# Transformer layer with HGRN and sparse-attention branches, gated mixing and layer norm

A Trainium2 kernel in Tile, and a series of changes to it. Each change is traced through the code, then its result is given.

The kernel projects 512 tokens with float32r high and low splits, runs a chunked HGRN recurrence and a compressed-plus-causal attention on the results, mixes the two through gates, and ends with an output projection and a layer norm. Python generators (`hgrn`, `cmp_kv`, `attn_scores` and others) are interleaved with the projection matmuls by `_Weave`, which advances them one tick every few contraction steps. Working tiles come from the `t2` pool with 67 slots of 512 fp32 columns; most projection weights stream through `strm`, and four PSUM pools of two slots each hold matmul outputs. Matmuls, transposes and DMA starts are kept in program order, and Tile orders the remaining work by the tiles that each instruction reads and writes.

## The inputs

The reference program's inputs, by name, type and shape:

~~~text
x: float32 [1, 512, 1024]
w_in: float32 [1, 1024, 5912]
b_in: float32 [1, 5912]
pe_cmp_k: float32 [1, 32, 64]
w_cmp_k1: float32 [1, 2048, 128]
w_cmp_k2: float32 [1, 128, 64]
pe_cmp_v: float32 [1, 32, 64]
w_cmp_v1: float32 [1, 2048, 128]
w_cmp_v2: float32 [1, 128, 64]
hgrn_lb_logits: float32 [2, 512]
hgrn_norm_g: float32 [1, 512]
w_branch_a: float32 [1, 512, 1024]
w_branch_b: float32 [1, 512, 1024]
w_out: float32 [1, 1024, 1024]
ln_g: float32 [1, 1024]
ln_b: float32 [1, 1024]
~~~

## The kernel

This version passes the check below.

~~~python
from contextlib import ExitStack
import numpy as np
import concourse.bass as bass
import concourse.tile as tile
from concourse import mybir
from concourse._compat import with_exitstack
F32 = mybir.dt.float32
F32R = mybir.dt.float32r
I32 = mybir.dt.int32
AF = mybir.ActivationFunctionType
ALU = mybir.AluOpType
AX = mybir.AxisListType
S = 512
DM = 1024
P = 128
KT = DM // P
NEG = -1.0e30
ALPHA = 2.0 ** 0.25
EPS = 1e-5
C_Q, C_KV, C_G, C_ZA, C_QB, C_F, C_I, C_ZB, C_GA, C_GB = (
    0, 512, 1280, 1304, 1816, 2328, 2840, 3352, 3864, 4888)
C_END = 5912
_COLS = {"kcmp": C_KV, "vcmp": C_KV + 128, "kslc": C_KV + 256, "v0": C_KV + 384,
         "kwin": C_KV + 512, "v1": C_KV + 640}
for _n, _c, _k in (("qb", C_QB, 4), ("q", C_Q, 4), ("zb", C_ZB, 4), ("za", C_ZA, 4),
                   ("ga", C_GA, 8), ("gb", C_GB, 8)):
    _COLS.update({"%s%d" % (_n, _i): _c + 128 * _i for _i in range(_k)})
SEQ = "kcmp vcmp kslc kwin q0 q1 v zb0 q2 zb1 q3 zb2 zb3 za0 za1 za2 za3".split()
M_TILES = ("qb0 qb1 qb2 qb3 " + " ".join(SEQ).replace(" v ", " v0 v1 ") + " "
           "ga0 gb0 ga1 gb1 ga2 gb2 ga3 gb3 ga4 gb4 ga5 gb5 ga6 gb6 ga7 gb7").split()
M_INDEX = {n: i for i, n in enumerate(M_TILES)}
NB = 4 + len(M_TILES)
NV, PV = 256 + 24, 320
BRANCH = [("b", 0), ("b", 2), ("a", 0), ("b", 4), ("a", 2), ("b", 6), ("a", 4), ("a", 6)]
def _columns(name):
    c = np.arange(_COLS[name], _COLS[name] + 128)
    if name[0] == "q" and name[1] != "b" or name[:2] == "za":
        c = _COLS[name[:-1] + "0"] + 64 * int(name[-1]) + np.r_[0:64, 256:320]
    return c
O_LB = NB
O_NG = O_LB + 8
O_PEK = O_NG + 4
O_PEV = O_PEK + 16
O_END = O_PEV + 16
K_ID, K_TRI, K_CM, K_RV, K_SM, K_COS, K_SIN, K_MASK, K_END = (
    0, 128, 256, 384, 388, 900, 1412, 1924, 2436)
D = dict(h0=8, h2=4, h3=6, h4=2, h5=8, h6=5, n0=3, n1=2, n2=10, c0=1, c1=6, c2=7, c3=7,
         r0=5, p0=5, p1=13, a0=1, a1=3, a2=1, a3=1, a4=1, a5=1, s0=14, s1=21, s2=0, s3=2)
class _Weave:
    def __init__(self):
        self.now, self.runs = 0, []
    def start(self, chain, delay=0):
        self.runs.append([chain, self.now + delay])
    def tick(self):
        for run in list(self.runs):
            if run[1] <= self.now:
                wait = next(run[0], None)
                if wait is None:
                    self.runs.remove(run)
                else:
                    run[1] = self.now + wait
        self.now += 1
    def drain(self):
        while self.runs:
            self.tick()
@with_exitstack
def layer_kernel(ctx: ExitStack, tc: tile.TileContext, xT, xn, w0, wi, wf, wv, small, brow, consts,
                 w1, w2, wbr, wout, lng, lnb, out):
    nc = tc.nc
    V, A, G = nc.vector, nc.scalar, nc.gpsimd
    class T:
        @staticmethod
        def matmul(*a, **k):
            return tc.keep_in_program_order(nc.tensor.matmul(*a, **k))
        @staticmethod
        def transpose(*a, **k):
            return tc.keep_in_program_order(nc.tensor.transpose(*a, **k))
    def dma(o, i):
        tc.keep_in_program_order(nc.sync.dma_start(o, i))
    cst = ctx.enter_context(tc.tile_pool(name="cst", bufs=1))
    strm = ctx.enter_context(tc.tile_pool(name="strm", bufs=3))
    t2 = ctx.enter_context(tc.tile_pool(name="t2", bufs=67))
    sm = ctx.enter_context(tc.tile_pool(name="sm", bufs=8))
    pa = ctx.enter_context(tc.tile_pool(name="pa", bufs=2, space=bass.MemoryType.PSUM))
    pss = ctx.enter_context(tc.tile_pool(name="pss", bufs=2, space=bass.MemoryType.PSUM))
    pst = ctx.enter_context(tc.tile_pool(name="pst", bufs=2, space=bass.MemoryType.PSUM))
    pso = ctx.enter_context(tc.tile_pool(name="pso", bufs=2, space=bass.MemoryType.PSUM))
    def T2(n=512, dt=F32):
        return t2.tile([P, n], dt, name="t2", tag="t2")
    def SM(n, name):
        return sm.tile([P, n], F32, name="sm_" + name, tag="sm")
    def PA():
        return pa.tile([P, 512], F32, name="pa", tag="pa")
    def PS():
        return pss.tile([P, 512], F32, name="pss", tag="pss")
    def PT():
        return pst.tile([P, 512], F32, name="pst", tag="pst")
    def PO():
        return pso.tile([P, 512], F32, name="pso", tag="pso")
    def dma_act(o, i):
        tc.keep_in_program_order(A.dma_start(o, i))
    def act_set(name):
        return tc.keep_in_program_order(A.preload_act_table_set(name)).ins
    def split2(src, dst_hi, dst_lo):
        A.copy(dst_hi, src)
        V.tensor_tensor(dst_lo, src, dst_hi.bitcast(F32), ALU.subtract)
    first = T2(), T2()
    halves = slice(0, 256), slice(256, 512)
    for n in halves:
        dma(first[0][:, n], xT[:, 0, n])
        dma_act(first[1][:, n], w0[0][:, n])
    act_set("sigmoid_and_others")
    zero = T2(128)
    V.memset(zero, 0.0)
    warm = PO()
    for _ in range(7):
        T.matmul(warm[:, 0:128], zero, zero, start=True, stop=True)
    sml = cst.tile([P, O_END], F32, name="sml")
    con = cst.tile([P, K_SM], F32, name="con")
    xh, xl = [], []
    fps = [PO(), PO(), PS(), PS()]
    for kt in range(KT):
        xr, wr = first if kt == 0 else (T2(), T2())
        if kt:
            dma(xr, xT[:, kt])
            dma(wr, w0[kt])
        if kt == 4:
            dma(sml, small)
        h, l, wh, wl = T2(dt=F32R), T2(dt=F32R), T2(dt=F32R), T2(dt=F32R)
        xh.append(h)
        xl.append(l)
        if kt == 0:
            for n in halves:
                A.copy(h[:, n], xr[:, n])
                tc.keep_in_program_order(V.tensor_copy(wh[:, n], wr[:, n]))
                tc.keep_in_program_order(V.tensor_tensor(l[:, n], xr[:, n], h[:, n].bitcast(F32), ALU.subtract))
                tc.keep_in_program_order(V.tensor_tensor(wl[:, n], wr[:, n], wh[:, n].bitcast(F32), ALU.subtract))
            for i, j in ((0, 0), (1, 0), (0, 1), (1, 1)):
                for a, b in ((wh, h), (wh, l), (wl, h)):
                    for m in (2 * j, 2 * j + 1):
                        T.matmul(fps[m][:, halves[i]], a[:, 128 * m:128 * m + 128], b[:, halves[i]],
                                 start=i == 0 and a is wh and b is h, stop=False)
            continue
        A.copy(h, xr)
        V.tensor_copy(wh, wr)
        V.tensor_tensor(l, xr, h.bitcast(F32), ALU.subtract)
        V.tensor_tensor(wl, wr, wh.bitcast(F32), ALU.subtract)
        for a, b in ((wh, h), (wh, l), (wl, h)):
            for m in range(4):
                T.matmul(fps[m], a[:, 128 * m:128 * m + 128], b, start=False,
                         stop=kt == KT - 1 and a is wl)
    order = M_TILES + ["br%s%d" % b for b in BRANCH]
    raws, parts = {}, {}
    def load(i):
        if i < len(order) and i not in raws:
            raws[i] = strm.tile([P, 1024], F32, name="wraw", tag="wraw")
            dma(raws[i], wf[i] if i < len(M_TILES) else wbr[i - len(M_TILES)])
    def split(i):
        if i < len(order) and i not in parts:
            hi = strm.tile([P, 1024], F32R, name="whi", tag="whi")
            lo = strm.tile([P, 1024], F32R, name="wlo", tag="wlo")
            split2(raws[i], hi, lo)
            parts[i] = hi, lo
    for i in range(3):
        load(i)
    smask, cosT, sinT, amask = [T2() for _ in range(4)]
    dma(con, consts[:, 0:K_SM])
    for i, t in enumerate((smask, cosT, sinT, amask)):
        dma(t, consts[:, K_SM + 512 * i:K_SM + 512 * i + 512])
    ident = con[:, K_ID:K_ID + 128]
    tri = con[:, K_TRI:K_TRI + 128].bitcast(I32)
    cmask = con[:, K_CM:K_CM + 128].rearrange("p (i n) -> p i n", n=32)
    rvalid = con[:, K_RV:K_RV + 4]
    def bias(m):
        return sml[:, m:m + 1]
    ones = cst.tile([P, 32], F32, name="ones")
    G.memset(ones, 1.0 / 128.0)
    hbias = cst.tile([P, NB], F32, name="hbias")
    epst = cst.tile([P, 1], F32, name="epst")
    G.memset(epst, EPS)
    V.tensor_scalar(hbias, sml[:, 0:NB], 0.5, None, ALU.mult)
    attn_sb = [T2() for _ in range(4)]
    for t in attn_sb:
        G.memset(t, 0.0)
    kcB = cst.tile([P, 64], F32, name="kcB")
    vv = cst.tile([P, 4, 2, 256], F32R, name="vv")
    asum = cst.tile([P, 4, 512], F32, name="asum")
    vcB = cst.tile([P, 4, 128], F32, name="vcB")
    G.memset(kcB, 0.0)
    G.memset(vcB, 0.0)
    split(0)
    sig_f = []
    for m in range(4):
        s = T2()
        A.activation(s, fps[m], AF.Sigmoid, bias=bias(m))
        sig_f.append(s)
    split(1)
    weave = _Weave()
    def proj(name):
        i = M_INDEX[name]
        load(i + 3)
        split(i + 2)
        hi, lo = parts[i]
        ps = PA()
        for kt in range(KT):
            if kt % 2 == 0:
                weave.tick()
            c = slice(128 * kt, 128 * kt + 128)
            T.matmul(ps, hi[:, c], xh[kt], start=kt == 0, stop=False)
            T.matmul(ps, hi[:, c], xl[kt], start=False, stop=False)
            T.matmul(ps, lo[:, c], xh[kt], start=False, stop=kt == KT - 1)
        return ps, 4 + i
    def proj_i(tt):
        c = slice(128 * tt, 128 * tt + 128)
        ps = PA()
        for kt in range(KT):
            if kt % 2 == 0:
                weave.tick()
            T.matmul(ps, xh[kt][:, c], wis[kt][0], start=kt == 0, stop=False)
            T.matmul(ps, xh[kt][:, c], wis[kt][1], start=False, stop=False)
            T.matmul(ps, xl[kt][:, c], wis[kt][0], start=False, stop=kt == KT - 1)
        v = T2()
        tc.keep_in_program_order(V.tensor_tensor(v, ps, bri, ALU.add))
        vi.append(v)
    vtail = []
    def split_vtail():
        for k in range(2):
            raw, hi, lo = T2(NV), T2(NV, F32R), T2(NV, F32R)
            dma(raw, wv[k])
            split2(raw, hi, lo)
            vtail.append((hi, lo))
    def proj_v():
        i = M_INDEX["v0"]
        load(i + 3)
        split(i + 2)
        load(i + 4)
        for tt in range(4):
            c = slice(128 * tt, 128 * tt + 128)
            ps = PA()
            for kt in range(KT):
                if kt % 4 == 0:
                    weave.tick()
                if kt < 6:
                    n = slice(PV * (kt % 3), PV * (kt % 3) + NV)
                    hi, lo = (t[:, n] for t in parts[i + kt // 3])
                else:
                    hi, lo = vtail[kt - 6]
                T.matmul(ps[:, 0:NV], xh[kt][:, c], hi, start=kt == 0, stop=False)
                T.matmul(ps[:, 0:NV], xh[kt][:, c], lo, start=False, stop=False)
                T.matmul(ps[:, 0:NV], xl[kt][:, c], hi, start=False, stop=kt == KT - 1)
            v = T2(NV)
            tc.keep_in_program_order(V.tensor_tensor(v, ps[:, 0:NV], brv, ALU.add))
            vd = vv[:, tt].rearrange("p b (g c) -> p b g c", c=64)
            v4 = v[:, 0:256].rearrange("p (b g c) -> p b g c", b=2, c=64)
            split2(v4, vd[:, :, 0:4:3], vd[:, :, 1:3])
            G.tensor_copy(gat[:, tt], v[:, 256:NV])
            vts.append(vv[:, tt])
        gates()
        split(i + 3)
    def silu_tile(name):
        ps, m = proj(name)
        s, dst = T2(), T2()
        A.activation(s, ps, AF.Sigmoid, bias=bias(m))
        V.scalar_tensor_tensor(dst, ps, bias(m), s, ALU.add, ALU.mult)
        return dst
    def evac(name):
        ps, m = proj(name)
        r = T2()
        A.activation(r, ps, AF.Identity, bias=bias(m))
        return r
    def chunks(ap):
        return ap.rearrange("p (t c s) -> p t c s", c=2, s=64)
    def transpose4(src, n=4):
        ps = PT()
        for j in range(n):
            T.transpose(ps[:, 128 * j:128 * j + 128], src[:, 128 * j:128 * j + 128], ident)
        return ps
    lbt = cst.tile([P, 8], F32, name="lbt")
    lb, oml = lbt[:, 0:4], lbt[:, 4:8]
    def lower_bounds():
        l0, l1 = sml[:, O_LB:O_LB + 4], sml[:, O_LB + 4:O_LB + 8]
        lmx, lex = SM(4, "lmx"), SM(8, "lex")
        V.tensor_tensor(lmx, l0, l1, ALU.max)
        V.tensor_tensor(lex[:, 0:4], l0, lmx, ALU.subtract)
        V.tensor_tensor(lex[:, 4:8], l1, lmx, ALU.subtract)
        A.activation(lex, lex, AF.Exp)
        V.tensor_tensor(lmx, lex[:, 0:4], lex[:, 4:8], ALU.add)
        V.reciprocal(lmx, lmx)
        V.tensor_tensor(lb, lex[:, 0:4], lmx, ALU.mult)
        V.tensor_scalar(oml, lb, -1.0, 1.0, ALU.mult, ALU.add)
    ob = [None] * 4
    klf, osq, exps, zs = {}, {}, [], {}
    ngh = cst.tile([P, 4], F32, name="ngh")
    V.tensor_scalar(ngh, sml[:, O_NG:O_NG + 4], 0.5, None, ALU.mult)
    def hgrn(h):
        k, lf = klf[h]
        b = T2()
        V.tensor_tensor_scan(b, smask, lf, 0.0, ALU.mult, ALU.add)
        bc, kc, qc = chunks(b), chunks(k), chunks(qs[h])
        bl = bc[:, :, :, 63]
        cm = SM(16, "cm").rearrange("p (w t c) -> p w t c", w=2, c=2)
        V.memset(cm[:, 0, :, 1], 0.0)
        V.tensor_copy(cm[:, 0, :, 0], bl[:, :, 0])
        V.tensor_tensor(cm[:, 1, :, 0], bl[:, :, 0], bl[:, :, 1], ALU.add)
        V.tensor_copy(cm[:, 1, :, 1], bl[:, :, 1])
        eb, e1, e2 = T2(), T2(), T2()
        for w, e in ((1, e2), (0, e1)):
            V.tensor_tensor(chunks(e), cm[:, w].unsqueeze(3).to_broadcast([P, 4, 2, 64]), bc, ALU.subtract)
        yield D["h2"]
        A.activation(e2, e2, AF.Exp)
        A.activation(e1, e1, AF.Exp)
        A.activation(eb, b, AF.Exp)
        ke = T2(256)
        kev = ke.rearrange("p (t s) -> p t s", s=64)
        A.activation(kev, bc[:, :, 0], AF.Exp, scale=-1.0)
        dlab = SM(4, "dlab")
        A.activation(dlab, cm[:, 1, :, 0], AF.Exp)
        V.tensor_tensor(e2, e2, k, ALU.mult)
        yield D["h3"]
        V.tensor_tensor(e1, e1, k, ALU.mult)
        qeM, qeo = T2(), T2(256)
        ebc, qmc = chunks(eb), chunks(qeM)
        qov = qeo.rearrange("p (t s) -> p t s", s=64)
        V.tensor_tensor(qov, qc[:, :, 1], ebc[:, :, 1], ALU.mult)
        V.tensor_tensor(kev, kev, kc[:, :, 0], ALU.mult)
        V.tensor_tensor(qmc[:, :, 0], qc[:, :, 0], ebc[:, :, 0], ALU.mult)
        V.tensor_tensor(qmc[:, :, 1], qov, ebc[:, :, 0, 63:64].to_broadcast([P, 4, 64]), ALU.mult)
        yield D["h4"]
        kMT = T2()
        ps = transpose4(e2, 3)
        A.copy(kMT[:, 0:384], ps[:, 0:384])
        pst_ = PS()
        for t in range(4):
            T.matmul(pst_[0:64, 128 * t:128 * t + 64], ke[:, 64 * t:64 * t + 64],
                     qeM[:, 128 * t:128 * t + 64], start=True, stop=True)
        for t in range(4):
            T.matmul(pst_[:, 128 * t + 64:128 * t + 128], e1[:, 128 * t:128 * t + 128],
                     qeo[:, 64 * t:64 * t + 64], start=True, stop=True)
        at = attn_sb[h]
        V.copy_predicated(at[0:64].rearrange("p (t s) -> p t s", s=128),
                          tri[0:64].unsqueeze(1).to_broadcast([64, 4, 128]),
                          pst_[0:64].rearrange("p (t s) -> p t s", s=128))
        V.copy_predicated(chunks(at[64:128])[:, :, 1],
                          tri[64:128, 64:128].unsqueeze(1).to_broadcast([64, 4, 64]),
                          chunks(pst_[64:128])[:, :, 1])
        yield D["h5"]
        while len(vi) < 4:
            yield 1
        vt = [vi[t][:, 128 * h:128 * h + 128] for t in range(4)]
        pu = PS()
        for t in range(3):
            c = slice(128 * t, 128 * t + 128)
            T.matmul(pu[:, c], kMT[:, c], vt[t], start=True, stop=True)
        st = T2()
        V.tensor_copy(st[:, 0:128], pu[:, 0:128])
        for t in (1, 2):
            c = slice(128 * t, 128 * t + 128)
            V.scalar_tensor_tensor(st[:, c], st[:, 128 * t - 128:128 * t], dlab[:, t:t + 1], pu[:, c],
                                   ALU.mult, ALU.add)
        yield D["h6"]
        po = PO()
        for t in range(4):
            c = slice(128 * t, 128 * t + 128)
            T.matmul(po[:, c], vt[t], at[:, c], start=t == 0, stop=False)
        for t in range(1, 4):
            c = slice(128 * t, 128 * t + 128)
            T.matmul(po[:, c], st[:, 128 * t - 128:128 * t], qeM[:, c], start=False, stop=t == 3)
        o, sq = T2(), T2()
        A.activation(sq, po, AF.Square)
        A.copy(o, po)
        osq[h] = o, sq
    def hgrn_norm():
        while len(osq) < 4:
            yield 1
        yield D["n0"]
        pm = PS()
        for h in range(4):
            T.matmul(pm[32 * h:32 * h + 32], ones, osq[h][1], start=True, stop=True)
        rs = T2()
        V.tensor_scalar(rs, pm, EPS, None, ALU.add)
        yield D["n1"]
        nat = act_set("natural_log_exp_and_others")
        with tc.issue_after(nat):
            A.activation(rs, rs, AF.Ln)
            A.activation(rs, rs, AF.Exp, scale=-0.5)
        exps.append(act_set("exp_and_others"))
        rms = []
        for h in range(4):
            rms.append(T2())
            for b in range(4):
                dma(rms[h][32 * b:32 * b + 32], rs[32 * h:32 * h + 32])
        yield D["n2"]
        for h in range(4):
            while "zb%d" % h not in zs:
                yield 1
            o = osq[h][0]
            G.tensor_tensor(o, o, rms[h], ALU.mult)
            yield 2
            V.scalar_tensor_tensor(o, o, ngh[:, h:h + 1], zs["zb%d" % h], ALU.mult, ALU.mult)
            ob[h] = T2(dt=F32R), T2(dt=F32R)
            split2(o, *ob[h])
            yield 1
    def cmp_hidden(a, de):
        tt = T2()
        for g in range(2):
            for r in range(2):
                dma(tt[64 * r:64 * r + 64, 256 * g:256 * g + 256],
                            de[64 * g:64 * g + 64, 256 * r:256 * r + 256])
        mv = [T2(), T2()]
        mvv = [t.rearrange("p (j g n) -> p j g n", j=8, g=2) for t in mv]
        for t in mvv:
            G.memset(t[:, :, :, 31], 0.0)
        yield D["c0"]
        pe = sml[:, (O_PEK, O_PEV)[a]:(O_PEK, O_PEV)[a] + 16]
        ttv = tt.rearrange("p (g n e) -> p g n e", g=2, e=8)
        for jh in range(2):
            V.tensor_tensor(mvv[jh][:, :, :, 0:31], ttv[:, :, jh:jh + 31].rearrange("p g n e -> p e g n"),
                            pe[:, 8 * jh:8 * jh + 8].unsqueeze(2).unsqueeze(3).to_broadcast([P, 8, 2, 31]),
                            ALU.add)
        mvs[a] = mv
    mvs, ready = [None, None], set()
    def cmp_kv():
        yield D["c1"]
        while None in mvs:
            yield 1
        hp = PS()
        for j in range(16):
            for a in range(2):
                T.matmul(hp[64 * a:64 * a + 64, 0:128], mvs[a][j // 8][:, 64 * (j % 8):64 * (j % 8) + 64],
                         w1s[a][j // 4][:, 128 * (j % 4):128 * (j % 4) + 128], start=j == 0, stop=j == 15)
            if j == 7:
                yield 1
        he, hs = T2(128), T2(128)
        A.activation(he, hp[:, 0:128], AF.Exp, scale=-1.0)
        V.tensor_scalar(he, he, 1.0, None, ALU.add)
        V.reciprocal(he, he)
        V.tensor_tensor(hs, hp[:, 0:128], he, ALU.mult)
        yield D["c2"]
        ps = PT()
        T.transpose(ps[:, 0:128], hs, ident)
        hT = T2()
        V.tensor_copy(hT[:, 0:64], ps[:, 0:64])
        V.tensor_copy(hT[:, 64:320].rearrange("p (g r n) -> p g r n", g=2, r=4),
                      ps[:, 64:128].rearrange("p (g n) -> p g n", g=2).unsqueeze(2).to_broadcast([P, 2, 4, 32]))
        yield D["c3"]
        ps = PT()
        T.matmul(ps[:, 0:64], w2s[:, 0:128], hT[:, 0:64], start=True, stop=True)
        for g in range(2):
            V.tensor_copy(kcB[64 * g:64 * g + 64, 32 * g:32 * g + 32], ps[64 * g:64 * g + 64, 32 * g:32 * g + 32])
        for g in range(2):
            ps = PT()
            T.matmul(ps[:, 0:64], hT[:, 64 + 128 * g:192 + 128 * g], w2s[:, 128:192], start=True, stop=True)
            for m in range(4):
                r = 32 * (2 * (m % 2) + g)
                dst = vcB[r:r + 32, m, 64 * g:64 * g + 64]
                if m % 2:
                    V.tensor_copy(dst, ps[r:r + 32, 0:64])
                else:
                    A.copy(dst, ps[r:r + 32, 0:64])
        ready.add("cmp")
    gat = cst.tile([P, 4, 24], F32, name="gat")
    gv = gat.rearrange("p i (h b) -> p i h b", b=3)
    def gates():
        gflat = gat.rearrange("p i c -> p (i c)")
        A.activation(gflat, gflat, AF.Exp, scale=-1.0)
        V.tensor_scalar(gflat, gflat, 1.0, 2.0, ALU.add, ALU.mult)
        V.reciprocal(gflat, gflat)
        V.tensor_tensor(gv[:, :, :, 0], gv[:, :, :, 0], rvalid.unsqueeze(2).to_broadcast([P, 4, 8]), ALU.mult)
        ready.add("gates")
    def rope(raw):
        rot, r = T2(), T2()
        for b in range(4):
            dma(rot[32 * b:32 * b + 32], raw[32 * (b ^ 1):32 * (b ^ 1) + 32])
        V.tensor_tensor(r, raw, cosT, ALU.mult)
        return r, rot
    KH = [cst.tile([P, 2, 512], F32R, name="kh%d" % g) for g in range(2)]
    KL = [cst.tile([P, 2, 512], F32R, name="kl%d" % g) for g in range(2)]
    def keys(br, raw):
        r, rot = rope(raw)
        yield D["r0"]
        V.tensor_tensor(rot, rot, sinT, ALU.mult)
        for g in range(2):
            kd = T2()
            gs = slice(64 * g, 64 * g + 64)
            for b in range(2):
                V.tensor_tensor(kd[64 * b:64 * b + 64], r[gs], rot[gs], ALU.add)
            split2(kd, KH[g][:, br], KL[g][:, br])
            yield 1
        ready.add("keys%d" % br)
    QAB = {}
    def queries(m, q):
        r, rot = rope(q)
        yield D["r0"]
        V.tensor_tensor(rot, rot, sinT, ALU.mult)
        V.tensor_tensor(r, r, rot, ALU.add)
        ta, tb = T2(dt=F32R), T2(dt=F32R)
        for t, a, b in ((ta, 0, 64), (tb, 64, 0)):
            A.copy(t[a:a + 64], r[a:a + 64])
            V.tensor_tensor(t[b:b + 64], r[a:a + 64], t[a:a + 64].bitcast(F32), ALU.subtract)
        QAB[m] = ta, tb
    PTc = {}
    def cmp_probs(c):
        while "cmp" not in ready:
            yield 1
        ps = PS()
        for m in range(2):
            for i in range(4):
                T.matmul(ps[:, 128 * i + 64 * m:128 * i + 64 * m + 64],
                         qraw[2 * c + m][:, 128 * i:128 * i + 128], kcB, start=True, stop=True)
            if m == 0:
                yield 1
        s = T2()
        s4 = s.rearrange("p (i h n) -> p i h n", i=4, n=32)
        s3 = s.rearrange("p (x n) -> p x n", n=32)
        mx = SM(16, "mx")
        V.tensor_tensor(s4, ps.rearrange("p (i h n) -> p i h n", i=4, n=32),
                        cmask.unsqueeze(2).to_broadcast([P, 4, 4, 32]), ALU.add)
        V.tensor_reduce(mx, s3, AX.X, ALU.max)
        V.tensor_tensor(s3, s3, mx.unsqueeze(2).to_broadcast([P, 16, 32]), ALU.subtract)
        A.activation(s, s, AF.Exp, scale=0.125)
        yield D["p0"]
        while "gates" not in ready:
            yield 1
        V.tensor_reduce(mx, s3, AX.X, ALU.add)
        V.reciprocal(mx, mx)
        for m in range(2):
            mxm = mx.rearrange("p (i m g) -> p i m g", i=4, m=2)[:, :, m]
            V.tensor_tensor(mxm, mxm, gv.rearrange("p i (g m) b -> p i g m b", g=2)[:, :, :, 2 * c + m, 0], ALU.mult)
        V.tensor_tensor(s3, s3, mx.unsqueeze(2).to_broadcast([P, 16, 32]), ALU.mult)
        yield D["p1"]
        ps = transpose4(s)
        PTc[c] = T2()
        A.copy(PTc[c], ps)
    units = [(i, brs) for i in range(3, -1, -1) for brs in (((0,), (1,)) if i >= 2 else ((0, 1),))]
    probs, pv_at = {}, [0]
    def attn_scores():
        while not {"keys0", "keys1", "gates"} <= ready or len(QAB) < 4:
            yield 1
        for u, (i, brs) in enumerate(units):
            while u - pv_at[0] > 1:
                yield 1
            n, nb = 128 * (i + 1), len(brs)
            for ab in range(2):
                mn, den = SM(4 * nb, "mn"), SM(4 * nb, "dn")
                ts = []
                for m in range(4):
                    qst = QAB[m][ab][:, 128 * i:128 * i + 128]
                    ps = PS()
                    if nb == 1:
                        dst, kk = ps[:, 0:n], (KH[ab][:, brs[0], 0:n], KL[ab][:, brs[0], 0:n])
                    else:
                        dst = ps[:, 0:2 * n].rearrange("p (b k) -> p b k", b=2)
                        kk = (KH[ab][:, :, 0:n], KL[ab][:, :, 0:n])
                    T.matmul(dst, qst, kk[0], start=True, stop=False)
                    T.matmul(dst, qst, kk[1], start=False, stop=True)
                    p = T2()
                    for x in range(nb):
                        c, k = slice(n * x, n * x + n), slice(nb * m + x, nb * m + x + 1)
                        V.tensor_tensor_reduce(out=p[:, c], in0=ps[:, c], in1=amask[:, 512 - n:512],
                                               op0=ALU.add, op1=ALU.min, scale=-0.125, scalar=3.0e38,
                                               accum_out=mn[:, k])
                        A.activation(p[:, c], p[:, c], AF.Exp, bias=mn[:, k], scale=-1.0, accum_out=den[:, k])
                    ts.append(p)
                    yield 1
                yield D["a0"]
                V.reciprocal(den, den)
                den3 = den.rearrange("p (m b) -> p m b", b=nb)
                V.tensor_tensor(den3, den3, gv[:, i, 4 * ab:4 * ab + 4, 1 + brs[0]:1 + brs[0] + nb], ALU.mult)
                for m in range(4):
                    for x in range(nb):
                        c, k = slice(n * x, n * x + n), slice(nb * m + x, nb * m + x + 1)
                        if m % 2:
                            A.mul(ts[m][:, c], ts[m][:, c], den[:, k])
                        else:
                            V.tensor_scalar(ts[m][:, c], ts[m][:, c], den[:, k], None, ALU.mult)
                probs[u, ab] = ts
    def attn_values():
        while len(PTc) < 2:
            yield 1
        for m in range(4):
            po = PO()
            T.matmul(po, vcB[:, m], PTc[m // 2], start=True, stop=True)
            A.copy(asum[:, m], po)
            yield 1
        acc = None
        for u, (i, brs) in enumerate(units):
            n, last = 128 * (i + 1), None
            while (u, 1) not in probs or len(vts) < 4:
                yield 1
            if brs[0] == 0:
                acc = PO(), PO()
                yield D["a1"]
            def products():
                x, j, pts = last
                for ab in range(2):
                    v = vts[j][:, brs[x], 128 * ab:128 * ab + 128]
                    for k in range(2):
                        T.matmul(acc[ab], v, pts[ab][k], start=brs[x] == 0 and j == 0 and k == 0,
                                 stop=brs[x] == 1 and j == i and k == 1)
            for x in range(len(brs)):
                for j in range(i + 1):
                    pts = []
                    for ab in range(2):
                        ps = PT()
                        for m in range(4):
                            T.transpose(ps[:, 128 * m:128 * m + 128],
                                        probs[u, ab][m][:, n * x + 128 * j:n * x + 128 * j + 128], ident)
                        t = T2(dt=F32R), T2(dt=F32R)
                        split2(ps, *t)
                        pts.append(t)
                        if ab == 0:
                            yield D["a2"]
                    if last:
                        products()
                    last = x, j, pts
                    yield D["a3"]
            pv_at[0] = u + 1
            yield D["a4"]
            products()
            if brs[-1] == 1:
                o = T2()
                for ab in range(2):
                    own, other = slice(64 * ab, 64 * ab + 64), slice(64 - 64 * ab, 128 - 64 * ab)
                    A.copy(o[own], acc[ab][other])
                    V.tensor_tensor(o[own], o[own], acc[ab][own], ALU.add)
                dst = asum[:, :, 128 * i:128 * i + 128]
                G.tensor_tensor(dst, dst, o.rearrange("p (m q) -> p m q", m=4), ALU.add)
        yield D["a5"]
        for m in range(4):
            while "za%d" % m not in zs:
                yield 1
            r = asum[:, m]
            V.tensor_tensor(r, r, zs["za%d" % m], ALU.mult)
            oa[m] = T2(dt=F32R), T2(dt=F32R)
            split2(r, *oa[m])
            yield 1
    oa = [None] * 4
    vi, vts, wis = [], [], []
    bri, brv = T2(), T2(NV)
    dma(bri, brow[:, 0:512].to_broadcast([P, 512]))
    dma(brv, brow[:, 512:512 + NV].to_broadcast([P, NV]))
    qs = []
    for m in range(4):
        for kt in (2 * m, 2 * m + 1):
            raw, hi, lo = T2(), T2(dt=F32R), T2(dt=F32R)
            dma(raw, wi[kt])
            split2(raw, hi, lo)
            wis.append((hi, lo))
        qs.append(silu_tile("qb%d" % m))
    w2s = T2(192)
    w1s = [[T2() for _ in range(4)] for _ in range(2)]
    dma(w2s, w2)
    for a in range(2):
        for j in range(4):
            dma(w1s[a][j], w1[a, :, 512 * j:512 * j + 512])
    nat = act_set("natural_log_exp_and_others")
    with tc.issue_after(nat):
        lower_bounds()
        for h in range(4):
            k, lf = T2(), T2()
            fg = sig_f[h]
            V.tensor_scalar(fg, fg, oml[:, h:h + 1], lb[:, h:h + 1], ALU.mult, ALU.add)
            V.tensor_scalar(k, fg, -1.0, 1.0, ALU.mult, ALU.add)
            A.activation(lf, fg, AF.Ln)
            klf[h] = k, lf
    exps.append(act_set("exp_and_others"))
    def cmp_tile(a, name):
        ps, m = proj(name)
        de = T2()
        A.activation(de.rearrange("p (r u) -> p r u", r=2), ps.rearrange("p (u r) -> p r u", r=2),
                     AF.Identity, bias=bias(m))
        weave.start(cmp_hidden(a, de))
    qraw = []
    def q_tile(m):
        qraw.append(evac("q%d" % m))
        weave.start(queries(m, qraw[m]))
    for t in range(4):
        weave.start(hgrn(t), D["h0"])
        proj_i(t)
    for name in SEQ:
        if name[1:] == "cmp":
            cmp_tile("kv".index(name[0]), name)
            if name[0] == "v":
                weave.start(cmp_kv())
            continue
        if name[0] == "k":
            weave.start(keys(int(name == "kwin"), evac(name)))
            continue
        if name[0] == "q":
            m = int(name[1])
            if m == 0:
                split_vtail()
            q_tile(m)
            if m == 1:
                weave.start(cmp_probs(0), D["s1"])
                weave.start(hgrn_norm(), D["s2"])
            if m == 3:
                weave.start(cmp_probs(1), D["s3"])
                weave.start(attn_scores(), D["s0"])
                weave.start(attn_values())
            continue
        if name == "v":
            proj_v()
            continue
        ps, m = proj(name)
        z, t = T2(), T2()
        A.activation(z, ps, AF.Identity, bias=bias(m))
        with tc.issue_after(exps[-1]):
            A.activation(t, ps, AF.Tanh, bias=hbias[:, m:m + 1], scale=0.5)
        V.scalar_tensor_tensor(z, t, 1.0, z, ALU.add, ALU.mult)
        zs[name] = z
    gm = {}
    for i in range(8):
        for c in "ab":
            name = "g%s%d" % (c, i)
            ps, m = proj(name)
            gm[name] = T2()
            with tc.issue_after(exps[-1]):
                A.activation(gm[name], ps, AF.Tanh, bias=hbias[:, m:m + 1], scale=0.5)
    wo, woraw = [], {}
    lg, lbn = [T2(), T2()], [T2(), T2()]
    def load_out(kt):
        if kt < 8:
            woraw[kt] = [T2(), T2()]
            for hf in range(2):
                dma(woraw[kt][hf], wout[kt, :, 512 * hf:512 * hf + 512])
    def minus_mean(src, scale=1.0):
        s = SM(2, "rsum")
        for hf in range(2):
            A.activation(src[hf], src[hf], AF.Identity, scale=scale, accum_out=s[:, hf:hf + 1])
        nm = SM(1, "nm")
        V.tensor_scalar(nm, s[:, 0:1], s[:, 1:2], -1.0 / DM, ALU.add, ALU.mult)
        return nm
    y, rb = [], {}
    load_out(0)
    for n, (mix, m0) in enumerate(BRANCH):
        i = len(M_TILES) + n
        load(i + 3)
        split(i + 2)
        load_out(n + 1)
        hi, lo = parts[i]
        if mix == "a" and m0 == 0:
            weave.drain()
        for m in (m0, m0 + 1):
            ps = (PA, PS)[m % 2]()
            for kt in range(4):
                if kt % 2 == 0:
                    weave.tick()
                o4 = (oa if mix == "a" else ob)[kt]
                c = slice(512 * (m - m0) + 128 * kt, 512 * (m - m0) + 128 * kt + 128)
                T.matmul(ps, hi[:, c], o4[0], start=kt == 0, stop=False)
                T.matmul(ps, hi[:, c], o4[1], start=False, stop=False)
                T.matmul(ps, lo[:, c], o4[0], start=False, stop=kt == 3)
            r = T2()
            V.scalar_tensor_tensor(r, gm["g%s%d" % (mix, m)], 1.0, ps, ALU.add, ALU.mult)
            if mix == "b":
                rb[m] = r
            else:
                V.tensor_tensor(r, r, rb[m], ALU.add)
                hl = T2(dt=F32R), T2(dt=F32R)
                split2(r, *hl)
                y.append(hl)
        hl = [(T2(dt=F32R), T2(dt=F32R)) for _ in range(2)]
        nm = minus_mean(woraw[n])
        for raw, (hi, lo) in zip(woraw[n], hl):
            A.activation(hi, raw, AF.Identity, bias=nm)
            V.scalar_tensor_tensor(lo, raw, nm, hi.bitcast(F32), ALU.add, ALU.subtract)
        wo.append(hl)
    for hf in range(2):
        n = slice(512 * hf, 512 * hf + 512)
        dma(lg[hf], lng[:, n].to_broadcast([P, 512]))
        dma(lbn[hf], lnb[:, n].to_broadcast([P, 512]))
    nat = act_set("sqrt_and_others")
    res = [[T2(), T2()] for _ in range(4)]
    for tt in range(4):
        for hf in range(2):
            dma(res[tt][hf], xn[128 * tt:128 * tt + 128, 512 * hf:512 * hf + 512])
        nm = minus_mean(res[tt], ALPHA)
        for hf in range(2):
            A.activation(res[tt][hf], res[tt][hf], AF.Identity, bias=nm)
    for tt in range(4):
        c = slice(128 * tt, 128 * tt + 128)
        last = tt == 3
        cuts = [(0, 0, 512), (1, 0, 256), (1, 256, 512)] if last else [(0, 0, 512), (1, 0, 512)]
        bst = SM(6 * len(cuts), "bst")
        xr = res[tt]
        bank = (PA, PS)[tt % 2]
        pso_ = [bank() for _ in cuts[:2]] + ([PT()] if last else [])
        seq = [(u, kt) for u in range(len(cuts)) for kt in range(8)]
        if tt == 0:
            seq = [(u, kt) for kt in range(8) for u in range(2)]
        for u, kt in seq:
            hf, a, b = cuts[u]
            hi, lo = wo[kt][hf]
            ps = pso_[u][:, 0:b - a]
            T.matmul(ps, y[kt][0][:, c], hi[:, a:b], start=kt == 0, stop=False)
            T.matmul(ps, y[kt][0][:, c], lo[:, a:b], start=False, stop=False)
            T.matmul(ps, y[kt][1][:, c], hi[:, a:b], start=False, stop=kt == 7)
            if kt == 7:
                V.scalar_tensor_tensor(xr[hf][:, a:b], ps, 0.5, xr[hf][:, a:b], ALU.mult, ALU.add)
                V.bn_stats(bst[:, 6 * u:6 * u + 6], xr[hf][:, a:b])
                if not (last and u == 2):
                    V.tensor_tensor(xr[hf][:, a:b], xr[hf][:, a:b], lg[hf][:, a:b], ALU.mult)
        ag = SM(2, "ag")
        V.bn_aggr(ag, bst[:, 0:6 * len(cuts)])
        rs = SM(1, "rs")
        with tc.issue_after(nat):
            A.activation(rs, ag[:, 1:2], AF.Sqrt, bias=epst)
        V.reciprocal(rs, rs)
        if last:
            V.tensor_tensor(xr[hf][:, a:b], xr[hf][:, a:b], lg[hf][:, a:b], ALU.mult)
        for hf in range(2):
            V.scalar_tensor_tensor(xr[hf], xr[hf], rs[:, 0:1], lbn[hf], ALU.mult, ALU.add)
            dma(out[c, 512 * hf:512 * hf + 512], xr[hf])
def _constants():
    c = np.zeros((128, K_END), np.float32)
    p = np.arange(128)
    c[:, K_ID:K_ID + 128] = np.eye(128)
    c[:, K_TRI:K_TRI + 128] = p[:, None] <= p[None, :]
    n = np.arange(32)
    for i in range(4):
        t = 128 * i + p
        c[:, K_CM + 32 * i:K_CM + 32 * i + 32] = np.where(
            (16 * n[None, :] + 31 <= t[:, None]) & (n[None, :] < 31), 0.0, NEG)
        c[:, K_RV + i] = t >= 31
    c[:, K_SM:K_SM + 512] = np.arange(512) % 64 != 0
    inv = (np.float32(10000.0) ** (-np.arange(0, 64, 2, dtype=np.float32) / np.float32(64))).astype(np.float32)
    ang = np.arange(512, dtype=np.float32)[None, :] * inv[p % 32][:, None]
    c[:, K_COS:K_COS + 512] = np.cos(ang)
    c[:, K_SIN:K_SIN + 512] = np.sin(ang) * np.where(p % 64 < 32, -1.0, 1.0)[:, None]
    c[:, K_MASK + 384:K_MASK + 512] = np.where(p[None, :] <= p[:, None], 0.0, NEG)
    return c
def kernel(**inputs):
    import concourse.bacc as _bacc
    from concourse.bass_utils import run_bass_kernel_spmd as _run
    a = {k: np.asarray(v) for k, v in inputs.items()}
    x, w, b = a["x"][0], a["w_in"][0], a["b_in"][0]
    f32 = np.float32
    xT = np.ascontiguousarray(x.T.reshape(8, 128, 512).transpose(1, 0, 2))
    w0 = np.ascontiguousarray(w[:, C_F:C_F + 512].reshape(8, 128, 512))
    wi = np.ascontiguousarray(w[:, C_I:C_I + 512].reshape(8, 128, 512))
    wf = np.zeros((len(M_TILES), 128, 8, 128), f32)
    small = np.zeros((128, O_END), f32)
    for m in range(4):
        small[:, m] = b[C_F + 128 * m:C_F + 128 * m + 128]
    for m, name in enumerate(M_TILES):
        c = _columns(name)
        wf[m] = w[:, c].reshape(8, 128, 128).transpose(1, 0, 2)
        small[:, 4 + m] = b[c]
    cv = np.r_[C_KV + 384:C_KV + 512, C_KV + 640:C_KV + 768, C_G:C_G + 24]
    wv = w[:, cv].reshape(8, 128, NV)
    for j in range(2):
        t = wf[M_INDEX["v%d" % j]].reshape(128, 1024)
        for k in range(3):
            t[:, PV * k:PV * k + NV] = wv[3 * j + k]
    brow = np.concatenate([b[C_I:C_I + 512], b[cv]])[None]
    lbl = a["hgrn_lb_logits"]
    for r in range(2):
        small[:, O_LB + 4 * r:O_LB + 4 * r + 4] = lbl[r].reshape(4, 128).T
    small[:, O_NG:O_NG + 4] = a["hgrn_norm_g"][0].reshape(4, 128).T
    for o, n in ((O_PEK, "pe_cmp_k"), (O_PEV, "pe_cmp_v")):
        small[:, o:o + 16] = a[n][0].reshape(16, 128).T
    w1 = np.stack([a[n][0].reshape(16, 128, 128).transpose(1, 0, 2).reshape(128, 2048)
                   for n in ("w_cmp_k1", "w_cmp_v1")])
    w2 = np.concatenate([a["w_cmp_k2"][0], a["w_cmp_k2"][0], a["w_cmp_v2"][0]], axis=1)
    wb = np.stack([a["w_branch_a"][0].reshape(2, 4, 64, 1024).transpose(1, 0, 2, 3).reshape(512, 1024),
                   a["w_branch_b"][0]]).reshape(2, 4, 128, 8, 128)
    wbr = np.stack([np.concatenate([wb["ab".index(c), :, :, m + j].transpose(1, 0, 2).reshape(128, 512)
                                    for j in range(2)], axis=1) for c, m in BRANCH])
    arrays_in = dict(
        xT=xT, xn=x, w0=w0, wi=wi,
        wf=wf.reshape(len(M_TILES), 128, 1024), wv=wv[6:], small=small, brow=brow, consts=_constants(),
        w1=w1, w2=w2, wbr=wbr, wout=a["w_out"][0].reshape(8, 128, 1024),
        lng=a["ln_g"][0:1], lnb=a["ln_b"][0:1])
    nc = _bacc.Bacc("TRN2", target_bir_lowering=False, num_devices=1)
    arrays, args = {}, []
    for name, v in arrays_in.items():
        v = np.ascontiguousarray(v)
        arrays["in_%s_dram" % name] = v
        args.append(nc.dram_tensor("in_%s_dram" % name, v.shape, mybir.dt.from_np(v.dtype),
                                   kind="ExternalInput").ap())
    args.append(nc.dram_tensor("out_0_dram", (S, DM), F32, kind="ExternalOutput").ap())
    with tile.TileContext(nc) as tc:
        layer_kernel(tc, *args)
    r = _run(nc, [arrays], core_ids=[0])
    return r.results[0]["out_0_dram"].reshape(1, S, DM)
~~~

## The check

Each version is built for the chip and then run in the instruction-level simulator with its race detector on. The run must end, and the outputs must be finite and agree with the reference within bounds. A version can fail by a data race (a PSUM bank conflict among them), a semaphore race, a deadlock, NaN or inf, wrong values, a read of memory that it has not written, or a refusal by the build. The simulator fills memory that was never written with NaN and refuses most reads of bytes that still belong to an earlier tile. Tile gives a tile its slot at its first write; tiles of one tag take their slots in the order in which the code first writes them, while other ready work may be reordered; a deadlock over slots is found when the kernel is built.

## Change 1, to the kernel above

~~~diff
--- before.py
+++ after.py
@@ -31,7 +31,7 @@
 M_INDEX = {n: i for i, n in enumerate(M_TILES)}
 NB = 4 + len(M_TILES)
 NV, PV = 256 + 24, 320
-BRANCH = [("b", 0), ("b", 2), ("a", 0), ("b", 4), ("a", 2), ("b", 6), ("a", 4), ("a", 6)]
+BRANCH = [("b", 0), ("b", 2), ("b", 4), ("a", 0), ("a", 2), ("b", 6), ("a", 4), ("a", 6)]
 def _columns(name):
     c = np.arange(_COLS[name], _COLS[name] + 128)
     if name[0] == "q" and name[1] != "b" or name[:2] == "za":
@@ -45,7 +45,7 @@
 K_ID, K_TRI, K_CM, K_RV, K_SM, K_COS, K_SIN, K_MASK, K_END = (
     0, 128, 256, 384, 388, 900, 1412, 1924, 2436)
 D = dict(h0=8, h2=4, h3=6, h4=2, h5=8, h6=5, n0=3, n1=2, n2=10, c0=1, c1=6, c2=7, c3=7,
-         r0=5, p0=5, p1=13, a0=1, a1=3, a2=1, a3=1, a4=1, a5=1, s0=14, s1=21, s2=0, s3=2)
+         r0=5, p0=5, p1=13, a0=1, a1=3, a2=1, a3=1, a4=1, a5=1, s0=14, s1=21, s2=0, s3=3)
 class _Weave:
     def __init__(self):
         self.now, self.runs = 0, []
@@ -389,7 +389,8 @@
             rms.append(T2())
             for b in range(4):
                 dma(rms[h][32 * b:32 * b + 32], rs[32 * h:32 * h + 32])
-        yield D["n2"]
+            yield 3
+        yield D["n2"] - 9
         for h in range(4):
             while "zb%d" % h not in zs:
                 yield 1
@@ -444,19 +445,20 @@
                       ps[:, 64:128].rearrange("p (g n) -> p g n", g=2).unsqueeze(2).to_broadcast([P, 2, 4, 32]))
         yield D["c3"]
         ps = PT()
-        T.matmul(ps[:, 0:64], w2s[:, 0:128], hT[:, 0:64], start=True, stop=True)
+        T.matmul(ps[:, 0:64], w2s[:, 0:128], hT[:, 0:64], start=True, stop=False)
+        for g in range(2):
+            T.matmul(ps[:, 64 + 64 * g:128 + 64 * g], hT[:, 64 + 128 * g:192 + 128 * g], w2s[:, 128:192],
+                     start=False, stop=g == 1)
         for g in range(2):
             V.tensor_copy(kcB[64 * g:64 * g + 64, 32 * g:32 * g + 32], ps[64 * g:64 * g + 64, 32 * g:32 * g + 32])
         for g in range(2):
-            ps = PT()
-            T.matmul(ps[:, 0:64], hT[:, 64 + 128 * g:192 + 128 * g], w2s[:, 128:192], start=True, stop=True)
             for m in range(4):
                 r = 32 * (2 * (m % 2) + g)
-                dst = vcB[r:r + 32, m, 64 * g:64 * g + 64]
+                dst, src = vcB[r:r + 32, m, 64 * g:64 * g + 64], ps[r:r + 32, 64 + 64 * g:128 + 64 * g]
                 if m % 2:
-                    V.tensor_copy(dst, ps[r:r + 32, 0:64])
+                    V.tensor_copy(dst, src)
                 else:
-                    A.copy(dst, ps[r:r + 32, 0:64])
+                    A.copy(dst, src)
         ready.add("cmp")
     gat = cst.tile([P, 4, 24], F32, name="gat")
     gv = gat.rearrange("p i (h b) -> p i h b", b=3)
@@ -731,13 +733,19 @@
         nm = SM(1, "nm")
         V.tensor_scalar(nm, s[:, 0:1], s[:, 1:2], -1.0 / DM, ALU.add, ALU.mult)
         return nm
+    def split_out(kt):
+        hl = [(T2(dt=F32R), T2(dt=F32R)) for _ in range(2)]
+        nm = minus_mean(woraw[kt])
+        for raw, (hi, lo) in zip(woraw[kt], hl):
+            A.activation(hi, raw, AF.Identity, bias=nm)
+            V.scalar_tensor_tensor(lo, raw, nm, hi.bitcast(F32), ALU.add, ALU.subtract)
+        wo.append(hl)
     y, rb = [], {}
-    load_out(0)
     for n, (mix, m0) in enumerate(BRANCH):
         i = len(M_TILES) + n
         load(i + 3)
         split(i + 2)
-        load_out(n + 1)
+        load_out(n)
         hi, lo = parts[i]
         if mix == "a" and m0 == 0:
             weave.drain()
@@ -760,12 +768,10 @@
                 hl = T2(dt=F32R), T2(dt=F32R)
                 split2(r, *hl)
                 y.append(hl)
-        hl = [(T2(dt=F32R), T2(dt=F32R)) for _ in range(2)]
-        nm = minus_mean(woraw[n])
-        for raw, (hi, lo) in zip(woraw[n], hl):
-            A.activation(hi, raw, AF.Identity, bias=nm)
-            V.scalar_tensor_tensor(lo, raw, nm, hi.bitcast(F32), ALU.add, ALU.subtract)
-        wo.append(hl)
+        if n >= 2:
+            split_out(n - 2)
+    split_out(6)
+    split_out(7)
     for hf in range(2):
         n = slice(512 * hf, 512 * hf + 512)
         dma(lg[hf], lng[:, n].to_broadcast([P, 512]))
@@ -784,7 +790,7 @@
         cuts = [(0, 0, 512), (1, 0, 256), (1, 256, 512)] if last else [(0, 0, 512), (1, 0, 512)]
         bst = SM(6 * len(cuts), "bst")
         xr = res[tt]
-        bank = (PA, PS)[tt % 2]
+        bank = (PT, PO, PA, PS)[tt]
         pso_ = [bank() for _ in cuts[:2]] + ([PT()] if last else [])
         seq = [(u, kt) for u in range(len(cuts)) for kt in range(8)]
         if tt == 0:
~~~

The change reorders `BRANCH`, spreads the `rms` loads over ticks, puts three products of `cmp_kv` into one `PT` tile, delays the `wout` splits by two branches, and gives the first two output tiles other PSUM pools. Two things are to be checked: whether the `start=False` matmuls overwrite columns 64:192 of `ps`, and whether the 67 `t2` slots cover the `woraw` tiles over their longer lives.

One `PT` tile of 512 fp32 columns, a whole bank, takes the three products. The first, with `start=True` and the 128 columns of `w2s[:, 0:128]` as stationary operand, writes all four quadrants. The Trainium skill's PSUM page says that such a matmul clears the written bits of the bank on those quadrants, and that a matmul without the flag overwrites where a bit is clear. `T` keeps program order, so 64:128 and 128:192 each meet clear bits and are overwritten. The copies into `kcB` read 0:64 and those into `vcB` read 64:192, all written.

At branch `n` from 2 on, `woraw` holds three pairs and `wo` four tiles per finished split: 6 + 4(n − 2) + 4 = 4n + 2 slots at most, against 4n + 8 before (4n + 6 at `n` = 7). At `weave.drain()` the sum is 6 + 4 = 10 against 4 + 8 = 12, while `rb` and `gm` total 16 in both. After the loop, `wo` 32, `y` 16, `woraw` 4, `lg` and `lbn` 4 and `res` 8 make at most 64 of 67.

Verdict: it passes the check.

Result: the version passed the check.

## Change 2, on top of change 1

~~~diff
--- before.py
+++ after.py
@@ -31,7 +31,7 @@
 M_INDEX = {n: i for i, n in enumerate(M_TILES)}
 NB = 4 + len(M_TILES)
 NV, PV = 256 + 24, 320
-BRANCH = [("b", 0), ("b", 2), ("b", 4), ("a", 0), ("a", 2), ("b", 6), ("a", 4), ("a", 6)]
+BRANCH = [("b", 0), ("b", 2), ("a", 0), ("b", 4), ("a", 2), ("b", 6), ("a", 4), ("a", 6)]
 def _columns(name):
     c = np.arange(_COLS[name], _COLS[name] + 128)
     if name[0] == "q" and name[1] != "b" or name[:2] == "za":
@@ -45,7 +45,7 @@
 K_ID, K_TRI, K_CM, K_RV, K_SM, K_COS, K_SIN, K_MASK, K_END = (
     0, 128, 256, 384, 388, 900, 1412, 1924, 2436)
 D = dict(h0=8, h2=4, h3=6, h4=2, h5=8, h6=5, n0=3, n1=2, n2=10, c0=1, c1=6, c2=7, c3=7,
-         r0=5, p0=5, p1=13, a0=1, a1=3, a2=1, a3=1, a4=1, a5=1, s0=14, s1=21, s2=0, s3=3)
+         r0=5, p0=5, p1=13, a0=1, a1=3, a2=1, a3=1, a4=1, a5=1, s0=14, s1=21, s2=0, s3=2)
 class _Weave:
     def __init__(self):
         self.now, self.runs = 0, []
@@ -389,8 +389,7 @@
             rms.append(T2())
             for b in range(4):
                 dma(rms[h][32 * b:32 * b + 32], rs[32 * h:32 * h + 32])
-            yield 3
-        yield D["n2"] - 9
+        yield D["n2"]
         for h in range(4):
             while "zb%d" % h not in zs:
                 yield 1
@@ -445,10 +444,7 @@
                       ps[:, 64:128].rearrange("p (g n) -> p g n", g=2).unsqueeze(2).to_broadcast([P, 2, 4, 32]))
         yield D["c3"]
         ps = PT()
-        T.matmul(ps[:, 0:64], w2s[:, 0:128], hT[:, 0:64], start=True, stop=False)
-        for g in range(2):
-            T.matmul(ps[:, 64 + 64 * g:128 + 64 * g], hT[:, 64 + 128 * g:192 + 128 * g], w2s[:, 128:192],
-                     start=False, stop=g == 1)
+        T.matmul(ps[:, 0:64], w2s[:, 0:128], hT[:, 0:64], start=True, stop=True)
         for g in range(2):
             V.tensor_copy(kcB[64 * g:64 * g + 64, 32 * g:32 * g + 32], ps[64 * g:64 * g + 64, 32 * g:32 * g + 32])
         for g in range(2):
~~~

The change restores the earlier `BRANCH` order, `s3` delay and unspread `rms` loads, and leaves one matmul, with `stop=True`, on the last `ps` tile of `cmp_kv`. Two things are to be checked: whether `rb[m]` is set before each "a" branch that adds it, and whether every column of `ps` that the copies into `kcB` and `vcB` read has been written by a matmul.

`BRANCH` now runs b0, b2, a0, b4, a2, b6, a4, a6. `rb[0]` and `rb[1]` are set at index 0 and added at index 2; `rb[2]` and `rb[3]` go from 1 to 4, `rb[4]` and `rb[5]` from 3 to 6, `rb[6]` and `rb[7]` from 5 to 7. `wbr` is packed from the same list, and `y` still grows from 0 to 7. This place holds.

In `cmp_kv` the last `ps = PT()` now receives one matmul, into `ps[:, 0:64]`. The copies into `kcB` read columns 0:32 and 32:64, which it wrote. The copies into `vcB` keep `ps[r:r + 32, 64 + 64 * g:128 + 64 * g]`, so they read columns 64:192, which no instruction writes in this tile.

The `pst` pool has two slots, both used earlier: `transpose4(e2, 3)` filled columns 0:384 and the transpose of `hs` filled 0:128. The first `vcB` copy, `g` 0 and `m` 0, reads `ps[0:32, 64:128]`, bytes that still belong to an earlier tile. On a chip `vcB` would take those stale transposes as compressed values.

Verdict: it reads memory that it has not written, or goes out of bounds.

Result: the version read memory that it had not written, or went out of bounds.

~~~text
RuntimeError: Attempt to read data for psum tensor pst_1387 (id: 41) accessed memory that's potentially conflicting with
  - pst_1111 (line 97, id: 28)
~~~

## Change 3, on top of change 1

~~~diff
--- before.py
+++ after.py
@@ -168,7 +168,7 @@
     for i, t in enumerate((smask, cosT, sinT, amask)):
         dma(t, consts[:, K_SM + 512 * i:K_SM + 512 * i + 512])
     ident = con[:, K_ID:K_ID + 128]
-    tri = con[:, K_TRI:K_TRI + 128].bitcast(I32)
+    tri = con[:, K_TRI:K_TRI + 256].bitcast(I32).rearrange("p (v s) -> p v s", v=2)
     cmask = con[:, K_CM:K_CM + 128].rearrange("p (i n) -> p i n", n=32)
     rvalid = con[:, K_RV:K_RV + 4]
     def bias(m):
@@ -211,14 +211,14 @@
             T.matmul(ps, lo[:, c], xh[kt], start=False, stop=kt == KT - 1)
         return ps, 4 + i
     def proj_i(tt):
-        c = slice(128 * tt, 128 * tt + 128)
         ps = PA()
         for kt in range(KT):
             if kt % 2 == 0:
                 weave.tick()
-            T.matmul(ps, xh[kt][:, c], wis[kt][0], start=kt == 0, stop=False)
-            T.matmul(ps, xh[kt][:, c], wis[kt][1], start=False, stop=False)
-            T.matmul(ps, xl[kt][:, c], wis[kt][0], start=False, stop=kt == KT - 1)
+            h, l = pair(xh[kt], tt), pair(xl[kt], tt)
+            T.matmul(ps, h, wis[kt][0], start=kt == 0, stop=False)
+            T.matmul(ps, h, wis[kt][1], start=False, stop=False)
+            T.matmul(ps, l, wis[kt][0], start=False, stop=kt == KT - 1)
         v = T2()
         tc.keep_in_program_order(V.tensor_tensor(v, ps, bri, ALU.add))
         vi.append(v)
@@ -268,6 +268,8 @@
         r = T2()
         A.activation(r, ps, AF.Identity, bias=bias(m))
         return r
+    def pair(ap, t):
+        return chunks(ap)[:, t, ::-1] if t % 2 else chunks(ap)[:, t]
     def chunks(ap):
         return ap.rearrange("p (t c s) -> p t c s", c=2, s=64)
     def transpose4(src, n=4):
@@ -327,22 +329,21 @@
         V.tensor_tensor(qmc[:, :, 1], qov, ebc[:, :, 0, 63:64].to_broadcast([P, 4, 64]), ALU.mult)
         yield D["h4"]
         kMT = T2()
-        ps = transpose4(e2, 3)
+        ps = PT()
+        for t in range(3):
+            T.transpose(ps[:, 128 * t:128 * t + 128], pair(e2, t), ident)
         A.copy(kMT[:, 0:384], ps[:, 0:384])
         pst_ = PS()
+        for u in range(2):
+            T.matmul(chunks(pst_)[:, 2 * u:2 * u + 2, 0], ke[:, 128 * u:128 * u + 128],
+                     qmc[:, 2 * u:2 * u + 2, 0], start=True, stop=True)
         for t in range(4):
-            T.matmul(pst_[0:64, 128 * t:128 * t + 64], ke[:, 64 * t:64 * t + 64],
-                     qeM[:, 128 * t:128 * t + 64], start=True, stop=True)
-        for t in range(4):
-            T.matmul(pst_[:, 128 * t + 64:128 * t + 128], e1[:, 128 * t:128 * t + 128],
+            T.matmul(pst_[:, 128 * t + 64:128 * t + 128], pair(e1, t),
                      qeo[:, 64 * t:64 * t + 64], start=True, stop=True)
         at = attn_sb[h]
-        V.copy_predicated(at[0:64].rearrange("p (t s) -> p t s", s=128),
-                          tri[0:64].unsqueeze(1).to_broadcast([64, 4, 128]),
-                          pst_[0:64].rearrange("p (t s) -> p t s", s=128))
-        V.copy_predicated(chunks(at[64:128])[:, :, 1],
-                          tri[64:128, 64:128].unsqueeze(1).to_broadcast([64, 4, 64]),
-                          chunks(pst_[64:128])[:, :, 1])
+        V.copy_predicated(at.rearrange("p (u v s) -> p u v s", u=2, v=2),
+                          tri.unsqueeze(1).to_broadcast([P, 2, 2, 128]),
+                          pst_.rearrange("p (u v s) -> p u v s", u=2, v=2))
         yield D["h5"]
         while len(vi) < 4:
             yield 1
@@ -822,7 +823,9 @@
     c = np.zeros((128, K_END), np.float32)
     p = np.arange(128)
     c[:, K_ID:K_ID + 128] = np.eye(128)
-    c[:, K_TRI:K_TRI + 128] = p[:, None] <= p[None, :]
+    for v in range(2):
+        key = p ^ 64 if v else p
+        c[:, K_TRI + 128 * v:K_TRI + 128 * v + 128] = key[:, None] <= p[None, :]
     n = np.arange(32)
     for i in range(4):
         t = 128 * i + p
~~~

The change swaps the 64-row halves of odd HGRN tiles through `pair`, computes the `ke` products two tiles at a time, and applies a two-part `tri` mask in one `copy_predicated`. Two things are to be checked: whether `vi`, `kMT` and `at` use the same key order in odd tiles, and whether all 256 columns of `tri` hold mask values when `copy_predicated` reads them.

`pair` puts the second chunk first for odd `t`, in the rows of `vi`, the transposes into `kMT` and the `e1` products; `ke[:, 128 * u:128 * u + 128]` puts the odd tile's first chunk on partitions 64:128. The intended order agrees. `tri` covers columns 128:384 of `con`, but `K_CM` is still 256, and `_constants` writes `cmask` over 256:384 after the `p ^ 64` mask. The odd half of `tri` is therefore `cmask`, a fault in the values that only a run could meet.

The build comes before any run. In `proj_i`, `h = pair(xh[kt], tt)` is the stationary operand, whose M columns must form one free dimension for the build to take it. For even `tt` the two halves, 64 apart, merge into 128 columns at step 1. For odd `tt` the pattern is two halves at step −64, each 64 columns at step 1: columns 64 to 127, then 0 to 63, with a jump of −127. It keeps two free dimensions.

`proj_i(0)` is accepted, and `proj_i(1)` is refused at `T.matmul(ps, h, wis[kt][0], start=kt == 0, stop=False)`.

Verdict: the build refuses it.

Result: the version was refused by the build.

~~~text
AssertionError: matmul: the stationary operand (lhsT) lowers to [[512, 128], [-64, 2], [1, 64]], which must be a [K, M] pattern with exactly one free dimension (got 3 dims including the partition dim); slice or rearrange lhsT so its free dims merge (the compiler back end: "RHS AP can only have one free dimension")
  line 893, in kernel: layer_kernel(tc, *args)
  line 682, in layer_kernel: proj_i(t)
  line 219, in proj_i: T.matmul(ps, h, wis[kt][0], start=kt == 0, stop=False)
  line 74, in matmul: return tc.keep_in_program_order(nc.tensor.matmul(*a, **k))
~~~

## Change 4, on top of change 1

~~~diff
--- before.py
+++ after.py
@@ -45,7 +45,7 @@
 K_ID, K_TRI, K_CM, K_RV, K_SM, K_COS, K_SIN, K_MASK, K_END = (
     0, 128, 256, 384, 388, 900, 1412, 1924, 2436)
 D = dict(h0=8, h2=4, h3=6, h4=2, h5=8, h6=5, n0=3, n1=2, n2=10, c0=1, c1=6, c2=7, c3=7,
-         r0=5, p0=5, p1=13, a0=1, a1=3, a2=1, a3=1, a4=1, a5=1, s0=14, s1=21, s2=0, s3=3)
+         r0=5, p0=5, p1=13, a0=1, a1=3, a2=1, a3=1, a4=1, a5=1, s0=14, s1=21, s2=0, s3=2)
 class _Weave:
     def __init__(self):
         self.now, self.runs = 0, []
@@ -168,7 +168,7 @@
     for i, t in enumerate((smask, cosT, sinT, amask)):
         dma(t, consts[:, K_SM + 512 * i:K_SM + 512 * i + 512])
     ident = con[:, K_ID:K_ID + 128]
-    tri = con[:, K_TRI:K_TRI + 128].bitcast(I32)
+    tri = con[:, K_TRI:K_TRI + 256].bitcast(I32).rearrange("p (v s) -> p v s", v=2)
     cmask = con[:, K_CM:K_CM + 128].rearrange("p (i n) -> p i n", n=32)
     rvalid = con[:, K_RV:K_RV + 4]
     def bias(m):
@@ -220,7 +220,11 @@
             T.matmul(ps, xh[kt][:, c], wis[kt][1], start=False, stop=False)
             T.matmul(ps, xl[kt][:, c], wis[kt][0], start=False, stop=kt == KT - 1)
         v = T2()
-        tc.keep_in_program_order(V.tensor_tensor(v, ps, bri, ALU.add))
+        if tt % 2:
+            for a, b in ((0, 64), (64, 0)):
+                tc.keep_in_program_order(V.tensor_tensor(v[a:a + 64], ps[b:b + 64], bri[b:b + 64], ALU.add))
+        else:
+            tc.keep_in_program_order(V.tensor_tensor(v, ps, bri, ALU.add))
         vi.append(v)
     vtail = []
     def split_vtail():
@@ -267,6 +271,12 @@
         ps, m = proj(name)
         r = T2()
         A.activation(r, ps, AF.Identity, bias=bias(m))
+        return r
+    def decayed(e, k):
+        r = T2()
+        for v in range(2):
+            rv, ev, kv = (t.rearrange("p (u v c s) -> p v u c s", u=2, v=2, c=2)[:, v] for t in (r, e, k))
+            V.tensor_tensor(rv[:, :, ::-1] if v else rv, ev, kv, ALU.mult)
         return r
     def chunks(ap):
         return ap.rearrange("p (t c s) -> p t c s", c=2, s=64)
@@ -315,9 +325,9 @@
         A.activation(kev, bc[:, :, 0], AF.Exp, scale=-1.0)
         dlab = SM(4, "dlab")
         A.activation(dlab, cm[:, 1, :, 0], AF.Exp)
-        V.tensor_tensor(e2, e2, k, ALU.mult)
+        k2 = decayed(e2, k)
         yield D["h3"]
-        V.tensor_tensor(e1, e1, k, ALU.mult)
+        k1 = decayed(e1, k)
         qeM, qeo = T2(), T2(256)
         ebc, qmc = chunks(eb), chunks(qeM)
         qov = qeo.rearrange("p (t s) -> p t s", s=64)
@@ -327,22 +337,19 @@
         V.tensor_tensor(qmc[:, :, 1], qov, ebc[:, :, 0, 63:64].to_broadcast([P, 4, 64]), ALU.mult)
         yield D["h4"]
         kMT = T2()
-        ps = transpose4(e2, 3)
+        ps = transpose4(k2, 3)
         A.copy(kMT[:, 0:384], ps[:, 0:384])
         pst_ = PS()
+        for u in range(2):
+            T.matmul(chunks(pst_)[:, 2 * u:2 * u + 2, 0], ke[:, 128 * u:128 * u + 128],
+                     qmc[:, 2 * u:2 * u + 2, 0], start=True, stop=True)
         for t in range(4):
-            T.matmul(pst_[0:64, 128 * t:128 * t + 64], ke[:, 64 * t:64 * t + 64],
-                     qeM[:, 128 * t:128 * t + 64], start=True, stop=True)
-        for t in range(4):
-            T.matmul(pst_[:, 128 * t + 64:128 * t + 128], e1[:, 128 * t:128 * t + 128],
+            T.matmul(pst_[:, 128 * t + 64:128 * t + 128], k1[:, 128 * t:128 * t + 128],
                      qeo[:, 64 * t:64 * t + 64], start=True, stop=True)
         at = attn_sb[h]
-        V.copy_predicated(at[0:64].rearrange("p (t s) -> p t s", s=128),
-                          tri[0:64].unsqueeze(1).to_broadcast([64, 4, 128]),
-                          pst_[0:64].rearrange("p (t s) -> p t s", s=128))
-        V.copy_predicated(chunks(at[64:128])[:, :, 1],
-                          tri[64:128, 64:128].unsqueeze(1).to_broadcast([64, 4, 64]),
-                          chunks(pst_[64:128])[:, :, 1])
+        V.copy_predicated(at.rearrange("p (u v s) -> p u v s", u=2, v=2),
+                          tri.unsqueeze(1).to_broadcast([P, 2, 2, 128]),
+                          pst_.rearrange("p (u v s) -> p u v s", u=2, v=2))
         yield D["h5"]
         while len(vi) < 4:
             yield 1
@@ -822,7 +829,9 @@
     c = np.zeros((128, K_END), np.float32)
     p = np.arange(128)
     c[:, K_ID:K_ID + 128] = np.eye(128)
-    c[:, K_TRI:K_TRI + 128] = p[:, None] <= p[None, :]
+    for v in range(2):
+        key = p ^ 64 if v else p
+        c[:, K_TRI + 128 * v:K_TRI + 128 * v + 128] = key[:, None] <= p[None, :]
     n = np.arange(32)
     for i in range(4):
         t = 128 * i + p
~~~

The change swaps odd tiles' 64-token halves when `proj_i` evacuates `ps` and when `decayed` writes `k1` and `k2`, pairs the `ke` matmuls, and masks with a 256-column `tri`. Two things are to be checked: whether the columns of `con` under `tri` carry only the two key masks, and whether `k1`, `k2`, `ke` and `vi` place each key on the same partition.

`tri` spans columns 128:384 of `con`. `_constants` writes the `p ^ 64` mask to 256:384, then the loop over `i` writes `cmask` at `K_CM + 32 * i` with `K_CM` still 256, over all 128 of those columns. For odd tiles `copy_predicated` thus tests `cmask` bits: 0.0 is false and `NEG` is true. At `s` = 3, `NEG` stands wherever 16·3 + 31 = 79 > p, so partitions 0:79 are admitted.

The key order itself agrees: `decayed` reverses the chunks of `k1` and `k2`, `proj_i` swaps the halves of `vi`, and `ke` puts the odd tile's first chunk on partitions 64:128.

Partitions 0:64 of an odd tile's first-chunk columns hold the even tile's keys, meant to be masked off. Key 63 against query 3 carries `exp(-b)` over 64 steps and `exp(b)` over 4, a net growth of 60 steps. At a gate of 0.5 that is 2^60, about 1.2e18, in each of 128 summed channels. These entries enter `at` and then `po`, and `A.activation(sq, po, AF.Square)` overflows fp32 above 1.8e19, giving inf.

Verdict: it produces NaN or inf.

Result: the version produced NaN or inf.

~~~text
NonfiniteError: dt.float32@pso_1146_set:[[512, 128], [1, 512]]_acted has 160 nonfinite elements, 0.244140625%
~~~

## Change 5, on top of change 1

~~~diff
--- before.py
+++ after.py
@@ -330,9 +330,9 @@
         ps = transpose4(e2, 3)
         A.copy(kMT[:, 0:384], ps[:, 0:384])
         pst_ = PS()
-        for t in range(4):
-            T.matmul(pst_[0:64, 128 * t:128 * t + 64], ke[:, 64 * t:64 * t + 64],
-                     qeM[:, 128 * t:128 * t + 64], start=True, stop=True)
+        for u in range(2):
+            T.matmul(chunks(pst_)[:, 2 * u:2 * u + 2, 0], ke[:, 128 * u:128 * u + 128],
+                     qmc[:, 2 * u:2 * u + 2, 0], start=True, stop=True)
         for t in range(4):
             T.matmul(pst_[:, 128 * t + 64:128 * t + 128], e1[:, 128 * t:128 * t + 128],
                      qeo[:, 64 * t:64 * t + 64], start=True, stop=True)
~~~

The change replaces four 64-row matmuls of `ke` and `qeM` into `pst_` with two 128-row matmuls, each covering the first chunks of two tiles. Two things are to be checked: whether the later `start=True` matmuls leave the data already in `pst_` intact, and whether partitions 0:64 of `pst_` hold each tile's own first-chunk keys where the first `copy_predicated` reads them.

The two new matmuls write the first 64 columns of tiles 0 and 1, then of tiles 2 and 3; the `e1` matmuls write columns `128 * t + 64:128 * t + 128`. No column is written twice. Each has `start=True`, and the Trainium skill's PSUM page says that this clears the bank's written bits and leaves its data. What is already in `pst_` stays.

The stationary operand `ke[:, 128 * u:128 * u + 128]` holds tile 2u's 64 first-chunk keys and then tile 2u+1's. Its column index becomes the output partition, so partitions 0:64 hold tile 2u's keys and 64:128 hold tile 2u+1's, for the queries of both tiles.

The first `copy_predicated` takes `pst_[0:64]` for all four tiles. For tiles 0 and 2 these are their own keys. For tiles 1 and 3 the first-chunk columns hold products with tile 0's and tile 2's keys, while their own lie on 64:128, where the second `copy_predicated` reads only chunk 1. `at` then multiplies `vt[1]` and `vt[3]` by the wrong scores, so the HGRN outputs of tokens 128:192 and 384:448 are wrong.

Verdict: it gives wrong values.

Result: the version gave wrong values.

~~~text
output 0 (1, 512, 1024): relative error 1.036e-01 (under 2e-2 is asked for); farthest at (0, 189, 155): 1.2514564990997314 for -9.572418212890625
~~~
